# A change to a kernel

A Trainium2 kernel in raw Bass for eight cores. Each change is traced through the code before it is run; then its result is given, and at the end why.

## The inputs

From the reference program:

~~~python
D_MODEL = 1024
BATCH = 1
SEQ = 128
DEPTH = 1
DEC_BATCH = 1
DEC_SEQ = 1024
PAST_LEN = 128
GRID_W = 64
N_ATT_HEADS = 8
ATT_HEAD_DIM = 64
ATT_WIDTH = N_ATT_HEADS * ATT_HEAD_DIM
WIN_ROWS = 8
WIN_COLS = 16
N_ML_HEADS = 4
ML_HEAD_DIM = 128
ML_WIDTH = N_ML_HEADS * ML_HEAD_DIM
MIX_WIDTH = ATT_WIDTH + ML_WIDTH
N_GATES = 4 * N_ML_HEADS
PROJ_WIDTH = 3 * ATT_WIDTH + 4 * ML_WIDTH + N_GATES
ML_CHUNK = 64
D_FF = 2816
CONV_WIDTH = 3
ROPE_THETA = 10000.0
Q_BLOCK = 128
EPS = 1e-6
kernel_name = 'hybrid_natten_mlstm_prefix_dit_step'
_drawn_inputs = setup_inputs
def setup_inputs(seed: int = 0) -> dict:
    key = jax.random.key(seed)
    ks = jax.random.split(key, 26)
    f32 = jnp.float32
    def nrm(k, shape, s=1.0):
        return jax.random.normal(k, shape, f32) * s
    L = DEPTH
    i_bias = nrm(ks[0], (L, 2, 1, N_ML_HEADS), 0.1)
    f_bias = jnp.linspace(3.0, 6.0, N_ML_HEADS, dtype=f32) + nrm(ks[1], (L, 2, 1, N_ML_HEADS), 0.1)
    b_gate = jnp.concatenate([i_bias, f_bias], axis=2).reshape(L, N_GATES)
    return {
        'x_prompt': nrm(ks[2], (BATCH, SEQ, D_MODEL)),
        'x_sample': nrm(ks[3], (DEC_BATCH, DEC_SEQ, D_MODEL)),
        'cache_k': nrm(ks[4], (DEC_BATCH, L, PAST_LEN, N_ATT_HEADS, ATT_HEAD_DIM)),
        'cache_v': nrm(ks[5], (DEC_BATCH, L, PAST_LEN, N_ATT_HEADS, ATT_HEAD_DIM)),
        'state_C': nrm(ks[6], (DEC_BATCH, L, 2, N_ML_HEADS, ML_HEAD_DIM, ML_HEAD_DIM), 0.1),
        'state_n': nrm(ks[7], (DEC_BATCH, L, 2, N_ML_HEADS, ML_HEAD_DIM), 0.1),
        'state_m': nrm(ks[8], (DEC_BATCH, L, 2, N_ML_HEADS), 0.5),
        'c': nrm(ks[9], (DEC_BATCH, D_MODEL)),
        'c_ctx': nrm(ks[10], (D_MODEL,)),
        'w_mod': nrm(ks[11], (L, D_MODEL, 6 * D_MODEL), 0.5 * D_MODEL ** -0.5),
        'b_mod': nrm(ks[12], (L, 6 * D_MODEL), 0.02),
        'norm1_g': 1.0 + nrm(ks[13], (L, D_MODEL), 0.02),
        'norm2_g': 1.0 + nrm(ks[14], (L, D_MODEL), 0.02),
        'w_in': nrm(ks[15], (L, D_MODEL, PROJ_WIDTH), D_MODEL ** -0.5),
        'b_gate': b_gate,
        'q_norm_g': 1.0 + nrm(ks[16], (L, ATT_HEAD_DIM), 0.02),
        'k_norm_g': 1.0 + nrm(ks[17], (L, ATT_HEAD_DIM), 0.02),
        'rpb': nrm(ks[18], (L, N_ATT_HEADS, 2 * WIN_ROWS - 1, 2 * WIN_COLS - 1), 0.1),
        'ml_norm_g': 1.0 + nrm(ks[19], (L, ML_WIDTH), 0.02),
        'w_out': nrm(ks[20], (L, MIX_WIDTH, D_MODEL), MIX_WIDTH ** -0.5),
        'w_up': nrm(ks[21], (L, D_MODEL, 2 * D_FF), D_MODEL ** -0.5),
        'conv_w': nrm(ks[22], (L, CONV_WIDTH, 2 * D_FF), CONV_WIDTH ** -0.5),
        'conv_b': nrm(ks[23], (L, 2 * D_FF), 0.02),
        'w_down': nrm(ks[24], (L, D_FF, D_MODEL), D_FF ** -0.5),
    }
def setup_inputs(seed=0):
    import zlib
    import numpy as np
    out = dict(_drawn_inputs(seed))
    spreads = {}
    factors = {'cache_k': 4.542,
     'cache_v': 3.4,
     'state_C': 8.0,
     'state_n': 8.0,
     'state_m': 8.0,
     'norm2_g': 8.0,
     'q_norm_g': 8.0,
     'k_norm_g': 8.203,
     'rpb': 49.611,
     'ml_norm_g': 25.117,
     'conv_b': 8.0}
    for name, (base, spread) in spreads.items():
        noise = np.random.default_rng([zlib.crc32(name.encode()), seed]).standard_normal(out[name].shape)
        drawn = base * np.exp(spread * noise) if base else spread * noise
        out[name] = __import__('jax').numpy.asarray(drawn.astype(out[name].dtype))
    for name, factor in factors.items():
        out[name] = (out[name] * factor).astype(out[name].dtype)
    return out
~~~

## The kernel

This version passes the check below. Parts that the changes do not touch are left out, as marked.

~~~python
from contextlib import ExitStack
import concourse.bass as bass
from concourse import mybir
F32 = mybir.dt.float32
F32R = mybir.dt.float32r
ALU = mybir.AluOpType
ACT = mybir.ActivationFunctionType
AX = mybir.AxisListType
CORES = 8
P = 128
D = 1024
KT = D // P
CTX = 128
LAT = 1024
GRID_W = 64
GRID_H = LAT // GRID_W
WIN_ROWS, WIN_COLS = 8, 16
AH, AD = 8, 64
# ... lines 19 to 27 left out
BLK = 512
LOG_AND_EXP = "natural_log_exp_and_others"
LATENT_CORES = CORES - 1
STEP = (LAT - 2) // LATENT_CORES
OWN = STEP + 2
NEAR = 5 * P
# ... lines 34 to 37 left out
CTX_AT = OWN - CTX
QT = OWN // 2
KEYS = NEAR + P
# ... lines 41 to 43 left out
DIRS = ((0, 0), (1, RB))
SC1, SH1, G1, SC2, SH2, G2 = range(6)
MOD_BLOCKS = 6 * D // BLK
# ... lines 47 to 54 stand in the diff
        out.extend(("m", b, k) for k in range(KT) for b in blocks)
    def weights(n):
        out.extend(("w", at[0] + i) for i in range(n))
        at[0] += n
    mod(0, 1)
    weights(GATE_N + IN_N // 2)
# ... lines 61 to 75 left out
STREAM = stream_order()
PLACE = {e: n for n, e in enumerate(STREAM)}
SPLITS = sum(1 for e in STREAM if e[0] == "w")
IN_AT = [GATE_N + IN_N * n for n in range(7)]
OUT_AT = GATE_N + 7 * IN_N
# ... lines 81 to 102 stand in the diff
    def __init__(self, eng, sem):
        self.eng, self.sem, self.k = eng, sem, 0
    def wait(self, ins):
        ins.then_inc(self.sem, 1)
        self.k += 1
        self.eng.wait_ge(self.sem, self.k)
class Weights:
# ... lines 110 to 141 stand in the diff
                else:
                    sp.wait_ge(self.mod_used, mod_turn(e[1]) * KT + e[2] + 1)
            sp.dma_start(self.raw_at(2 * q, 2), self.io["stream"][:, 2 * q:2 * q + 2, :]).then_inc(self.raw_in[PAIR_SLOT[q]], 16)
            self.loaded += 1
    def wait_raw(self, eng, e):
        q = PLACE[e] // 2
# ... lines 148 to 184 stand in the diff
    if not first:
        low()
    mm = pe.matmul(out, a[0], b, start=first, stop=last)
    return low() if first else mm
def three(pe, out, a, b, first, last):
    pe.matmul(out, a[0], b[0], start=first, stop=False)
# ... lines 191 to 194 left out
COLS = {}
for _name, _n in (("c", KT), ("b_mod", 6 * KT), ("gains", 2 * KT), ("b_gate", 1), ("qk_gain", 2), ("ml_gain", MH), ("m_init", 1),
                  ("flag", 1), ("edge", 1), ("conv_w", 3 * 2 * FT), ("conv_b", 2 * FT)):
    COLS[_name] = slice(sum(s.stop - s.start for s in COLS.values()), sum(s.stop - s.start for s in COLS.values()) + _n)
# ... lines 199 to 203 left out
def project(nc, io, keep, w, right):
    with ExitStack() as ctx, ExitStack() as far:
        def sb(name, shape, dt=F32):
            return ctx.enter_context(nc.sbuf_tensor(name, shape, dt))
        def ps(name, n):
            return ctx.enter_context(nc.psum_tensor(name, [P, n], F32))
# ... lines 210 to 215 stand in the diff
        keep["v_ml"] = v_ml = space[:, TT * MW:].rearrange("p (t h n) -> p t h n", t=TT, h=MH)
        h_far = far.enter_context(nc.sbuf_tensor("pj_h_far", [P, KT, 2, FAR], F32R, side="right"))
        far.close()
        keep["kT"] = kT = right.enter_context(nc.sbuf_tensor("keysT", [P, HP, KEYS], F32, side="right"))
        keep["v_at"] = v_at = right.enter_context(nc.sbuf_tensor("values", [P, AT, AW], F32, side="right"))
# ... lines 221 to 304 left out
        def _(sp):
            for j in range(4):
                sp.dma_start(xT[:, 2 * j:2 * j + 2, :], io["xT"][:, 2 * j:2 * j + 2, :]).then_inc(x_in[j], 16)
            w.load(sp, PLACE["m", 10, 0] + R)
        @block.gpsimd
        def _(pool):
            link = Links(pool, pool_link)
            def low_far(k):
                pool.wait_ge(far_shifted, k + 1)
                pool.tensor_tensor(h_far[:, k, 1, :], xT[:, k, NEAR:], h_far[:, k, 0, :].bitcast(F32), ALU.subtract).then_inc(h_lo_far, 1)
# ... lines 315 to 318 left out
            pool.wait_ge(w.released, IN_AT[MK] + KT)
            pool.dma_start(kT[:, :, NEAR:], io["cache_kT"]).then_inc(context_in, 16)
            pool.dma_start(v_at[:, NT, :], io["cache_v"]).then_inc(context_in, 16)
            for t in range(NT):
                pool.wait_ge(ak_summed, t + 1)
                link.wait(pool.tensor_scalar(ak_sum[:, t, :], ak_sum[:, t, :], 1.0 / AD, EPS, ALU.mult, ALU.add))
                pool.tensor_tensor(ak_sum[:, t, :], ak_sum[:, t, :], half[:, :], ALU.pow).then_inc(ak_rstd, 1)
            pool.wait_ge(context_in, 32)
        def wait_kv(eng, b, t):
            if t == TT - 1:
                eng.wait_ge(w.released, IN_AT[b] + KT)
            else:
                eng.wait_ge(kv_done, (TT - 1) * (b - MV) + t + 1)
# ... lines 332 to 346 left out
        def wait_tile(eng, b, t, done):
            if t == NT - 1:
                eng.wait_ge(w.released, IN_AT[b] + KT)
            else:
                eng.wait_ge(done, t + 1)
        @block.tensor
        def _(pe):
            def mod_slices(b, ks):
                for k in ks:
                    raw = w.wait_raw(pe, ("m", b, k))
                    pe.matmul(mod_row_bank(b), csilu[:, k:k + 1], raw, start=(k == 0), stop=(k == KT - 1)).then_inc(w.mod_taken, 1)
# ... lines 358 to 432 left out
            first, rest = range(KT // 2), range(KT // 2, KT)
# ... lines 434 to 617 left out
        def _(dve):
# ... lines 619 to 626 left out
            def mod_block(b, ks=range(KT)):
# ... lines 628 to 631 left out
                for k in ks:
                    raw = w.wait_raw(dve, ("m", b, k))
# ... lines 634 to 694 left out
            dve.wait_ge(w.released, GATE_N)
            bias = cols[:, COLS["b_gate"]]
            dve.scalar_tensor_tensor(out=li[:, :], in0=rows[0:RW, :], scalar=bias[0:RW], in1=li[:, :], op0=ALU.add, op1=ALU.add)
            link.wait(dve.tensor_scalar(run[:, :], rows[64:64 + RW, :], bias[64:64 + RW], None, ALU.add))
            dve.scalar_tensor_tensor(out=row_tmp, in0=run[:, :], scalar=-1.0, in1=run[:, :], op0=ALU.mult, op1=ALU.max).then_inc(soft_in, 1)
            dve.wait_ge(soft_out, 1)
            link.wait(dve.scalar_tensor_tensor(out=run[:, :], in0=run[:, :], scalar=0.0, in1=row_tmp, op0=ALU.min, op1=ALU.subtract))
            link.wait(dve.tensor_tensor(lf[:, :], run[:, :], lf[:, :], ALU.mult))
            link.wait(dve.tensor_tensor_scan(run[:, OWN:], lf[:, OWN:], lf[:, OWN:], 0.0, ALU.add, ALU.min))
            dve.tensor_tensor(tiny[:, 1:2], run[:, TOK - 1:TOK], cols[0:RW, COLS["m_init"]], ALU.add)
            link.wait(dve.tensor_tensor(li[:, OWN:], li[:, OWN:], lf[:, OWN:], ALU.subtract))
# ... lines 706 to 710 left out
            dve.tensor_scalar(tiny[:, 3:4], tiny[:, 2:3], -1.0, None, ALU.mult).then_inc(state_m, 1)
# ... lines 712 to 716 left out
            link.wait(dve.tensor_tensor(res[:, 0, :], own[:, 1, :], res[:, 2, :], ALU.subtract))
# ... lines 718 to 762 left out
            def add_own(b, to):
                for c, bank in enumerate(own_banks(b)):
                    dve.wait_ge(own_read, (MQ, MO, AQ).index(b) * 4 + c + 1)
# ... lines 766 to 772 left out
            link.wait(dve.tensor_scalar(q_gain[:, :], cols[:, COLS["qk_gain"]][:, 0:1], AD ** -0.5, None, ALU.mult))
# ... lines 774 to 776 left out
            def scale_ak(t):
# ... lines 778 to 781 left out
                dve.tensor_tensor(heads(ak_norm[t % 2]), heads(token_bank(t)), ak_sum[:, t, :].rearrange("p (h a) -> p h a", a=1).to_broadcast([P, AH, AD]),
                                  ALU.mult).then_inc(ak_scaled, 1)
# ... lines 784 to 790 left out
            link.wait(dve.tensor_tensor(q[:, :, :], q[:, :, :], angles("cos_q", MH), ALU.mult))
            dve.tensor_tensor(flat, flat, q_tmp, ALU.add)
            dve.wait_ge(own_sum, 12)
            dve.tensor_tensor(rms_sq, q_raw, q_raw, ALU.mult).then_inc(rms_in, 1)
# ... lines 795 to 811 left out
UNITS = AH * 2
def mix(nc, io, keep, w):
    with ExitStack() as ctx:
        def sb(name, shape, dt=F32):
            return ctx.enter_context(nc.sbuf_tensor(name, shape, dt))
        def sem(name):
            return ctx.enter_context(nc.semaphore(name))
# ... lines 819 to 824 stand in the diff
        state = sb("mx_state", [P, 2, MH, HD])
        n_rep = [sb(f"mx_n_rep{j}", [P, P]) for j in range(2)]
        k_own = sb("mx_k_own", [P, MH, 2, P])
# ... lines 828 to 835 left out
        bias = [sb(f"mx_bias{j}", [P, KEYS]) for j in range(3)]
# ... lines 837 to 840 left out
        low = sb("mx_low", [P, UNITS])
# ... lines 842 to 877 left out
        summed = sem("mx_summed")
        heads_taken = sem("mx_heads_taken")
        vec_link = sem("mx_vec_link")
# ... lines 881 to 890 stand in the diff
            return big[pair][:, n % 2 * BLK:n % 2 * BLK + width]
        def score_bank(n):
            return (singles if n == 1 else big[n % 2])[0:QT, 0:KEYS]
        @block.sync
        def _(sp):
            def load_bias(n):
                if n >= 3:
                    sp.wait_ge(biased, n - 2)
                sp.dma_start(bias[n % 3][0:QT, :], io["bias"][n]).then_inc(bias_in[n % 3], 16)
            sp.dma_start(causal[:, :, :, :], io["causal"]).then_inc(causal_in, 16)
            sp.dma_start(state[:, :, :, :], io["start"]).then_inc(start_in, 16)
            for n in range(3):
                load_bias(n)
            sp.dma_start(io["new_k"], kT[:, :, 0:OWN]).then_inc(outs, 16)
            sp.dma_start(io["new_v"], v_at[:, 0:2, :]).then_inc(outs, 16)
            sp.dma_start(io["new_m"], keep["m_out"][:, :]).then_inc(outs, 16)
            ahead = PLACE["m", MOD_BLOCKS - 2, 0] + R
            w.load(sp, ahead // 2 * 2)
            sp.wait_ge(state_done, N)
            sp.dma_start(io["new_state"], state[:, :, :, :]).then_inc(outs, 16)
            for n in range(UNITS):
                if n + 3 < UNITS:
                    load_bias(n + 3)
                w.load(sp, (ahead + sum(m < n for m in MOD_AT)) // 2 * 2)
            w.load(sp, (ahead + 2 * KT) // 2 * 2)
            sp.wait_ge(outs, 64)
        @block.gpsimd
        def _(pool):
            for n in range(N):
                if n >= 2:
                    pool.wait_ge(upd_done, n - 1)
# ... lines 922 to 928 stand in the diff
                if n >= 2:
                    pe.wait_ge(bc_read, n - 1)
# ... lines 931 to 963 left out
            def at_scores(n):
# ... lines 965 to 976 left out
                pe.matmul(out[:, BLK:KEYS], q, kT[:, h // 2, BLK:KEYS], start=True, stop=True).then_inc(scored, 1)
# ... lines 978 to 1029 left out
        def _(act):
            link = Links(act, act_link)
            def spread(n):
# ... lines 1033 to 1035 left out
                act.activation(bc[n % 3][:, :], bank(0, n, NR), ACT.Copy).then_inc(bc_read, 1)
# ... lines 1037 to 1039 left out
            def spread_n(n):
# ... lines 1041 to 1043 left out
                act.activation(n_rep[n % 2][:, :], ones[:, :], ACT.Identity, scale=state[:, n % 2, n // 2, MD:HD]).then_inc(n_done, 1)
            for t in range(2):
                act.wait_ge(turned, t + 1)
                act.activation(k_own[:, :, t, :], one[2 + t][:, :].rearrange("p (h n) -> p h n", h=MH), ACT.Copy).then_inc(turned_read, 1)
# ... lines 1048 to 1053 left out
            def exps(n):
                act.wait_ge(biased, n + 1)
                p = prob[n % 3][0:QT, :]
                act.activation(p, p, ACT.Exp, scale=-1.0, bias=low[0:QT, n:n + 1], accum_out=total[0:QT, n:n + 1]).then_inc(expd, 1)
            def take_probs(n):
# ... lines 1059 to 1061 left out
                act.activation(probT[n % 2], one[n % 2][:, 0:AT * QT].rearrange("p (t n) -> p t n", t=AT), ACT.Copy).then_inc(taken, 1)
# ... lines 1063 to 1067 left out
            for n in range(UNITS + 4):
# ... lines 1069 to 1077 left out
                if n == GATED - 2:
                    act.wait_ge(h_sum_read, 2)
                    link.wait(act.activation(den[:, 0, :, :], den[:, 0, :, :], ACT.Ln, scale=1.0 / MD, bias=keep["eps"][:, 0:1]))
                    act.activation(den[:, 0, :, :], den[:, 0, :, :], ACT.Exp, scale=-0.5).then_inc(h_rstd, 1)
                if n == GATED + 1:
                    act.wait_ge(h_out, 1)
                    act.activation(mixed[:, HP:, 0, :], num[:, 1, :, :], ACT.Copy).then_inc(ml_hi, 1)
        @block.vector
        def _(dve):
# ... lines 1087 to 1097 left out
            def queries(n):
                if n >= 2:
                    dve.wait_ge(nd_done, n - 1)
                dve.tensor_tensor(qw[n % 2][:, :], q_ml[:, n // 2, :], bc[n % 3][:, OWN:2 * OWN], ALU.mult).then_inc(qw_done, 1)
            def new_state(n):
# ... lines 1103 to 1106 left out
                dve.scalar_tensor_tensor(out=c, in0=c, scalar=bc[n % 3][:, 3 * OWN:3 * OWN + 1], in1=one[n % 2][:, 0:HD],
                                         op0=ALU.mult, op1=ALU.add).then_inc(state_done, 1)
# ... lines 1109 to 1113 left out
            def take(n):
# ... lines 1115 to 1118 left out
                link.wait(dve.scalar_tensor_tensor(out=d, in0=out[:, OWN:], scalar=-1.0, in1=bc[n % 3][:, 2 * OWN:3 * OWN], op0=ALU.mult, op1=ALU.max))
                link.wait(dve.tensor_tensor(d, d, out[:, OWN:], ALU.max))
                link.wait(dve.reciprocal(d, d))
                dve.tensor_tensor(num[:, r, h, :], out[:, 0:OWN], d, ALU.mult).then_inc(nd_read, 1)
# ... lines 1123 to 1125 left out
            def add_bias(n):
# ... lines 1127 to 1130 left out
                dve.tensor_tensor_reduce(prob[n % 3][0:QT, :], score_bank(n), bias[n % 3][0:QT, :], -1.0, 3e38, ALU.add, ALU.min,
                                         low[0:QT, n:n + 1]).then_inc(biased, 1)
# ... lines 1133 to 1135 left out
            def mod_slice(j):
                b, k = MOD_BLOCKS - 2 + j // KT, j % KT
                raw = w.wait_raw(dve, ("m", b, k))
# ... lines 1139 to 1143 left out
                else:
                    dve.wait_ge(w.mod_used, mod_turn(b) * KT + k)
                    op = dve.scalar_tensor_tensor(out=a, in0=raw, scalar=keep["csilu"][:, k:k + 1], in1=a, op0=ALU.mult, op1=ALU.add)
                op.then_inc(w.mod_used, 1)
# ... lines 1148 to 1158 left out
            for n in range(UNITS + 4):
# ... lines 1160 to 1163 left out
                if n == 4:
                    take_sums(1)
                if 2 <= n <= UNITS + 1:
# ... lines 1167 to 1174 stand in the diff
                if n == GATED:
                    dve.wait_ge(h_rstd, 1)
                    link.wait(dve.tensor_tensor(num[:, 0, :, :], num[:, 0, :, :], den[:, 0, :, :], ALU.mult))
                    for h in range(MH):
                        g = COLS["ml_gain"].start + h
                        op = dve.scalar_tensor_tensor(out=num[:, 1, h, :], in0=num[:, 0, h, :], scalar=cols[:, g:g + 1], in1=keep["o_gate"][:, h, :],
                                                      op0=ALU.mult, op1=ALU.mult)
                    op.then_inc(h_out, 1)
                if n == GATED + 2:
# ... lines 1184 to 1190 stand in the diff
            return ctx.enter_context(nc.semaphore(name))
        w.grow(nc, ctx)
        cols, modc, mixed = keep["cols"], keep["mod"], keep["mix"]
        xo = sb("fi_x", [P, KT, OWN])
        x1 = sb("fi_x1", [P, KT, OWN])
        sq = xn = y = sb("fi_y", [P, KT, OWN])
        rstd = sb("fi_rstd", [P, OWN])
        gain = sb("fi_gain", [P, KT])
        h2 = sb("fi_h2", [P, KT, 2, OWN], F32R)
# ... lines 1200 to 1205 stand in the diff
        heads_turned = sem("fi_heads_turned")
        heads_hi = sem("fi_heads_hi")
        heads_lo = sem("fi_heads_lo")
        x_in = sem("fi_x_in")
        x1_done = sem("fi_x1_done")
        squared = sem("fi_squared")
        g2_out = sem("fi_g2_out")
        g2_read = sem("fi_g2_read")
        summed = sem("fi_summed")
        rstd_done = sem("fi_rstd_done")
# ... lines 1216 to 1221 stand in the diff
        conv_done = sem("fi_conv_done")
        silu_done = sem("fi_silu_done")
        g_done = sem("fi_g_done")
# ... lines 1225 to 1228 left out
        x1_cols = sem("fi_x1_cols")
# ... lines 1230 to 1232 left out
        block = ctx.enter_context(nc.Block())
        U = UP_BLOCKS
        HALF = KT // 2
        def out_slices(b):
# ... lines 1237 to 1248 stand in the diff
            w.load(sp, len(STREAM))
            for first, end in ((0, 4), (4, 7), (7, KT)):
                sp.wait_ge(y_done, end)
                sp.dma_start(io["y"][:, first:end, :], y[:, first:end, :]).then_inc(y_out, 16)
            sp.wait_ge(y_out, 48)
        @block.gpsimd
        def _(pool):
# ... lines 1256 to 1269 stand in the diff
                at = slice(c * P, c * P + P)
                return pair(pe, out[:, c, 0:2 * OWN], w.parts(i, at), x, first, last)
            for half in range(2):
# ... lines 1273 to 1275 left out
            def by_columns(out, slices, xs, first, done):
                for c in range(4):
                    for n, i in enumerate(slices):
# ... lines 1279 to 1281 left out
                        if c == 3:
                            mm.then_inc(w.released, 1)
                    if c < 3:
                        mm.then_inc(done, 1)
            for n, i in enumerate(out_slices(0)):
# ... lines 1287 to 1291 left out
                mm.then_inc(w.released, 1)
# ... lines 1293 to 1297 left out
            for j in range(KT):
                mm = pe.matmul(banks[1][:, 0, j:j + 1], keep["mod_acc"][j // 4][:, j % 4 * P:(j % 4 + 1) * P], keep["ones"][:, 0:1], start=True, stop=True)
            mm.then_inc(g2_out, 1)
            for b in range(U):
                if b == 1:
                    pe.wait_ge(g2_read, 1)
                if b >= 2:
# ... lines 1305 to 1315 stand in the diff
                rest = FT - KT if d else FT
                for f in range(rest):
                    i = DOWN_AT + d * FT + f
# ... lines 1319 to 1323 left out
                    mm.then_inc(w.released, 1)
            by_columns(banks[(U + 1) % 2], range(SPLITS - KT, SPLITS), lambda n: g[:, rest + n, :, :], False, y_cols)
        @block.scalar
        def _(act):
            link = Links(act, act_link)
            def square(k):
                act.wait_ge(x1_done, k + 1)
                act.activation(sq[:, k, :], x1[:, k, :], ACT.Square).then_inc(squared, 1)
# ... lines 1332 to 1342 stand in the diff
            link.wait(act.activation(rstd[:, :], banks[0][:, 0, 0:OWN], ACT.Ln, scale=1.0 / D, bias=keep["eps"][:, 0:1]))
            act.activation(rstd[:, :], rstd[:, :], ACT.Exp, scale=-0.5).then_inc(rstd_done, 1)
            for k in range(KT):
# ... lines 1346 to 1352 stand in the diff
                    act.wait_ge(u_done, b - 1)
                act.activation(lows[b % 2][:, :, :], banks[b % 2][:, :, OWN:2 * OWN], ACT.Copy).then_inc(lows_read, 1)
            def centre(b):
# ... lines 1356 to 1358 left out
                for c in range(4):
# ... lines 1360 to 1362 left out
                    act.activation(conv[b % 2][:, c, :], u[b % 2][:, c, :], ACT.Identity, scale=cols[:, tap:tap + 1], bias=cols[:, off:off + 1])\
# ... lines 1364 to 1366 left out
                act.activation(conv[b % 2][:, 0:2, :], conv[b % 2][:, 0:2, :], ACT.Silu).then_inc(silu_done, 1)
            def high_g(b):
                act.wait_ge(g_done, b + 1)
# ... lines 1370 to 1383 stand in the diff
            def gated(out, tiles, acc, gate, done, x):
                for part in range(2):
                    for j in tiles:
                        m = mod_at(gate, j)
                        op = dve.scalar_tensor_tensor(out=out[:, j, :], in0=acc[:, j % 4, part * OWN:(part + 1) * OWN], scalar=modc[:, m:m + 1],
                                                      in1=(out if part else x)[:, j, :], op0=ALU.mult, op1=ALU.add)
# ... lines 1390 to 1393 left out
            def gated_by_columns(out, acc, gate, done, x, cols_done, end, beside=lambda k: None):
                for c in range(4):
                    dve.wait_ge(*((cols_done, c + 1) if c < 3 else (w.released, end)))
                    gated(out, [4 + c], acc, gate, done, x)
                    beside(4 + c)
            dve.scalar_tensor_tensor(out=gain[:, :], in0=modc[:, SC2 * KT:(SC2 + 1) * KT], scalar=1.0, in1=cols[:, COLS["gains"]][:, KT:2 * KT],
                                     op0=ALU.add, op1=ALU.mult)
            for half in range(2):
                at = slice(half * QT, (half + 1) * QT)
# ... lines 1403 to 1412 stand in the diff
                m = SH2 * KT + k
# ... lines 1414 to 1419 stand in the diff
                dve.scalar_tensor_tensor(out=xn[:, k, :], in0=x1[:, k, :], scalar=gain[:, k:k + 1], in1=rstd[:, :], op0=ALU.mult, op1=ALU.mult)\
                   .then_inc(x_scaled, 1)
                if k:
                    low_h2(k - 1)
            low_h2(KT - 1)
# ... lines 1425 to 1431 stand in the diff
                    dve.wait_ge(conv_done, 4 * (b - 1))
                dve.tensor_tensor(u[b % 2][:, :, :], banks[b % 2][:, :, 0:OWN], lows[b % 2][:, :, :], ALU.add).then_inc(u_done, 1)
            def sides(b):
                to, x = conv[b % 2], u[b % 2]
                for c in range(4):
                    tap = COLS["conv_w"].start + 3 * ((c // 2) * FT + 2 * b + c % 2)
# ... lines 1438 to 1441 left out
                for c in range(4):
                    tap = COLS["conv_w"].start + 3 * ((c // 2) * FT + 2 * b + c % 2)
                    dve.scalar_tensor_tensor(out=to[:, c, 0:OWN - 1], in0=x[:, c, 1:OWN], scalar=cols[:, tap + 2:tap + 3], in1=to[:, c, 0:OWN - 1],
                                             op0=ALU.mult, op1=ALU.add).then_inc(conv_done, 1)
            def gate(b):
# ... lines 1447 to 1450 left out
                dve.tensor_tensor(gx[b % 2][:, :, :], conv[b % 2][:, 0:2, :], conv[b % 2][:, 2:4, :], ALU.mult).then_inc(g_done, 1)
            for b in range(U):
# ... lines 1453 to 1463 stand in the diff
            gated_by_columns(y, banks[(U + 1) % 2], G2, y_done, x1, y_cols, SPLITS)
def first_slot(core):
    return STEP * core
def token_lists(core):
# ... lines 1468 to 1470 left out
    lo, hi = LAT, 0
    for q in range(a, e):
# ... lines 1473 to 1475 left out
        lo, hi = min(lo, rs * GRID_W + cs), max(hi, (rs + WIN_ROWS - 1) * GRID_W + cs + WIN_COLS)
    lo, hi = min(lo, a), max(hi, e)
    assert hi - lo <= NEAR
    more = NEAR - (hi - lo)
    lo, more = lo - min(more, lo), more - min(more, lo)
    hi += more
    before, after = np.arange(a - 1, -1, -1), np.arange(e, LAT)
    nb, na = a - lo, hi - e
    return np.concatenate([np.arange(a, e), before[:nb], after[:na], before[nb:], after[na:]])
def core_constants(core):
# ... lines 1486 to 1489 left out
    at = np.arange(TOK)
# ... lines 1491 to 1509 left out
    pairs = np.kron(np.eye(2, dtype=f), np.ones((AD, AD), f))
# ... lines 1511 to 1529 left out
        at = np.nonzero((kr >= rs) & (kr < rs + WIN_ROWS) & (kc >= cs) & (kc < cs + WIN_COLS))
# ... lines 1531 to 1535 left out
def lay_out(inp):
# ... lines 1537 to 1543 left out
    order = (1, 0, 2, 4, 3, 5)
# ... lines 1545 to 1550 left out
    for place, first in ((0, 0), (RB, 2 * MH), (64, MH), (64 + RB, 3 * MH)):
# ... lines 1552 to 1572 left out
    for core in range(CORES):
# ... lines 1574 to 1576 left out
        else:
            x = np.zeros((TOK, D), f)
            ctx = a["x_prompt"][0]
            x[CTX_AT:OWN], x[OWN:OWN + CTX], x[OWN + CTX:OWN + 2 * CTX] = ctx, ctx[::-1], ctx
        xT = np.ascontiguousarray(x.T.reshape(KT, P, TOK).transpose(1, 0, 2))
        cols = np.concatenate([by_partition(a["c"][0] if latent else a["c_ctx"]), b_mod, gains, b_gate, qk, by_partition(a["ml_norm_g"][0]),
# ... lines 1583 to 1589 left out
def program(nc, io):
    with ExitStack() as ctx, ExitStack() as right:
        keep = {}
        def keeping(name, shape, dt=F32, to=ctx):
            keep[name] = to.enter_context(nc.sbuf_tensor("keep_" + name, shape, dt))
# ... lines 1595 to 1611 left out
def kernel(**inputs):
# ... lines 1613 to 1632 left out
    ctx = got[LATENT_CORES]
# ... lines 1634 to 1638 left out
~~~

## The check

Each version is built for the chip and then run in the instruction-level simulator with its race detector on. The run must end, and the outputs must be finite and agree with the reference within bounds. A version can fail by a data race, a semaphore race, a deadlock, NaN or inf, wrong values, a read of memory that it has not written, or a refusal by the build. The simulator fills memory that was never written with NaN and refuses most reads of bytes that still belong to an earlier tile.

## Change 1, to the kernel above

~~~diff
--- before.py
+++ after.py
@@ -47,8 +47,9 @@
 GATE_N, IN_N, UP_BLOCKS, DOWN_N = 2, KT, 2 * FF // BLK, FT
 MV, MK, MQ, MO, AQ, AK, AV = range(7)
 MOD_ON_TENSOR = (1, 3)
-S, S_LATE = 9, 19
-R, R_LATE = 12, 18
+S, S_MIX, S_END = 9, 10, 14
+R, R_END = 12, 26
+WHOLE = (KT - 2, KT - 1)
 def stream_order():
     out, at = [], [0]
     def mod(*blocks):
@@ -81,22 +82,32 @@
 UP_AT = OUT_AT + 2 * KT
 OUT_ORDER = [*range(HP, KT), *range(HP)]
 DOWN_AT = UP_AT + UP_BLOCKS * KT
-SPLIT_LATE = OUT_AT + S
-RAW_LATE = (PLACE["w", SPLIT_LATE] + R) // 2 * 2
-def slots(first, later, change, n):
-    order = list(range(first, later)) + [(change + j) % first for j in range(first)]
-    return [i % first if i < change else order[(i - change) % later] for i in range(n)]
-SPLIT_SLOT = slots(S, S_LATE, SPLIT_LATE, SPLITS)
-PAIR_SLOT = slots(R // 2, R_LATE // 2, RAW_LATE // 2, (len(STREAM) + 1) // 2)
+def pair_slots(pairs, grow):
+    slot, before, fresh, oldest, made = [], [], [], [], 0
+    for q in range(pairs):
+        for at, n in grow:
+            if q == at:
+                fresh.extend(range(made, n))
+                made = n
+        before.append(None if fresh else oldest.pop(0))
+        slot.append(fresh.pop(0) if fresh else slot[before[q]])
+        oldest.append(q)
+    return slot, before
+def whole(i):
+    return UP_AT <= i < DOWN_AT and (i - UP_AT) % KT in WHOLE
+LATE_PAIRS = [i for i in range(OUT_AT, SPLITS, 2) if not whole(i)]
+def late_turn(i):
+    return LATE_PAIRS.index(i - i % 2)
+RAW_END = (PLACE["w", OUT_AT + S_MIX] + R) // 2
+PAIR_SLOT, PAIR_BEFORE = pair_slots((len(STREAM) + 1) // 2, ((0, R // 2), (RAW_END, R_END // 2)))
+LATE_SLOT, LATE_BEFORE = pair_slots(len(LATE_PAIRS), ((0, S_MIX // 2), (S_MIX // 2, S_END // 2)))
 def mod_at(part, k):
     return k // 4 * 2 * 4 + part * 4 + k % 4 if part in (SC1, SH1) else part * KT + k
 MOD_ON_VECTOR = [b for b in range(MOD_BLOCKS) if b not in MOD_ON_TENSOR]
 def mod_turn(b):
     return (MOD_ON_TENSOR if b in MOD_ON_TENSOR else MOD_ON_VECTOR).index(b)
-def high_on_vector(i):
-    return OUT_AT <= i < SPLIT_LATE or i >= SPLIT_LATE and i % 8 in (2, 6)
-def low_on_pool(i):
-    return OUT_AT <= i < SPLIT_LATE or i % 2 == 1 and (i >= OUT_AT or i < GATE_N + KT)
+def early_on_pool(i):
+    return i % 2 == 1 and i < GATE_N + KT
 def count(which, i, value=True):
     return sum(1 for j in range(i + 1) if which(j) == value)
 class Links:
@@ -110,32 +121,45 @@
     def __init__(self, nc, ctx, io):
         self.io = io
         self.raw = ctx.enter_context(nc.sbuf_tensor("raw_slices", [P, R, BLK], F32))
+        sem = lambda name: ctx.enter_context(nc.semaphore(name))
+        self.raw_in = [sem(f"raw_in{j}") for j in range(R_END // 2)]
+        self.mod_used, self.mod_taken = sem("mod_used"), sem("mod_taken")
+        self.hi_act = sem("hi_act")
+        self.lo_dve, self.lo_pool = sem("lo_dve"), sem("lo_pool")
+        self.late_hi, self.late_lo = sem("late_hi"), sem("late_lo")
+        self.released = sem("released")
+        self.more = ExitStack()
+        self.loaded = 0
+    def early(self, nc, ctx):
         self.hi = ctx.enter_context(nc.sbuf_tensor("high_slices", [P, S, BLK], F32R))
         self.lo = ctx.enter_context(nc.sbuf_tensor("low_slices", [P, S, BLK], F32R))
-        sem = lambda name: ctx.enter_context(nc.semaphore(name))
-        self.raw_in = [sem(f"raw_in{j}") for j in range(R_LATE // 2)]
-        self.mod_used, self.mod_taken = sem("mod_used"), sem("mod_taken")
-        self.hi_act, self.hi_dve = sem("hi_act"), sem("hi_dve")
-        self.lo_dve, self.lo_pool = sem("lo_dve"), sem("lo_pool")
-        self.released = sem("released")
-        self.loaded = 0
+    def late(self, nc):
+        more = self.more.enter_context
+        self.late_parts = [[more(nc.sbuf_tensor(name, [P, S_MIX, BLK], F32R)) for name in ("late_high_slices", "late_low_slices")]]
     def grow(self, nc, ctx):
-        self.raw_more = ctx.enter_context(nc.sbuf_tensor("more_raw_slices", [P, R_LATE - R, BLK], F32))
-        self.hi_more = ctx.enter_context(nc.sbuf_tensor("more_high_slices", [P, S_LATE - S, BLK], F32R))
-        self.lo_more = ctx.enter_context(nc.sbuf_tensor("more_low_slices", [P, S_LATE - S, BLK], F32R))
+        self.raw_more = ctx.enter_context(nc.sbuf_tensor("more_raw_slices", [P, R_END - R, BLK], F32))
+        self.late_parts.append([ctx.enter_context(nc.sbuf_tensor(name, [P, S_END - S_MIX, BLK], F32R)) for name in ("more_high_slices", "more_low_slices")])
     def raw_at(self, place, n=1):
         at = 2 * PAIR_SLOT[place // 2] + place % 2
         ring, at = (self.raw, at) if at < R else (self.raw_more, at - R)
         return ring[:, at:at + n, :] if n > 1 else ring[:, at, :]
+    def late_pair(self, q):
+        at = 2 * LATE_SLOT[q]
+        (hi, lo), at = (self.late_parts[0], at) if at < S_MIX else (self.late_parts[1], at - S_MIX)
+        return hi[:, at:at + 2, :], lo[:, at:at + 2, :]
     def parts(self, i, cols=slice(0, BLK)):
-        at = SPLIT_SLOT[i]
-        return (self.hi[:, at, cols], self.lo[:, at, cols]) if at < S else (self.hi_more[:, at - S, cols], self.lo_more[:, at - S, cols])
+        if i < OUT_AT:
+            return self.hi[:, i % S, cols], self.lo[:, i % S, cols]
+        hi, lo = self.late_pair(late_turn(i))
+        return hi[:, i % 2, cols], lo[:, i % 2, cols]
     def load(self, sp, until):
         while 2 * self.loaded < min(until, len(STREAM)):
             q = self.loaded
-            before = 2 * q - (R if 2 * q < RAW_LATE else R_LATE)
-            for e in STREAM[max(before, 0):max(before + 2, 0)]:
-                if e[0] == "w":
+            before = PAIR_BEFORE[q]
+            for e in [] if before is None else STREAM[2 * before:2 * before + 2]:
+                if e[0] == "w" and whole(e[1]):
+                    sp.wait_ge(self.released, e[1] + 1)
+                elif e[0] == "w":
                     self.wait_low(sp, e[1])
                 elif e[1] in MOD_ON_TENSOR:
                     sp.wait_ge(self.mod_taken, mod_turn(e[1]) * KT + e[2] + 1)
@@ -148,37 +172,42 @@
         eng.wait_ge(self.raw_in[PAIR_SLOT[q]], 16 * PAIR_SLOT[:q + 1].count(PAIR_SLOT[q]))
         return self.raw_at(PLACE[e])
     def wait_low(self, eng, i):
-        pool = low_on_pool(i)
-        eng.wait_ge(self.lo_pool if pool else self.lo_dve, count(low_on_pool, i, pool))
-    def high(self, eng, i):
-        raw = self.wait_raw(eng, ("w", i))
-        before = i - (S if i < SPLIT_LATE else S_LATE)
-        if before >= 0:
-            eng.wait_ge(self.released, before + 1)
-        if high_on_vector(i):
-            eng.tensor_copy(self.parts(i)[0], raw).then_inc(self.hi_dve, 1)
+        if i >= OUT_AT:
+            eng.wait_ge(self.late_lo, late_turn(i) + 1)
         else:
-            eng.activation(self.parts(i)[0], raw, ACT.Copy).then_inc(self.hi_act, 1)
-    def low(self, eng, i):
-        vec = high_on_vector(i)
-        eng.wait_ge(self.hi_dve if vec else self.hi_act, count(high_on_vector, i, vec))
-        hi, lo = self.parts(i)
-        eng.tensor_tensor(lo, self.raw_at(PLACE["w", i]), hi.bitcast(F32), ALU.subtract)\
-           .then_inc(self.lo_pool if low_on_pool(i) else self.lo_dve, 1)
+            pool = early_on_pool(i)
+            eng.wait_ge(self.lo_pool if pool else self.lo_dve, count(early_on_pool, i, pool))
     def act(self, act, slices):
         for i in slices:
-            if not high_on_vector(i):
-                self.high(act, i)
+            raw = self.wait_raw(act, ("w", i))
+            if i >= S:
+                act.wait_ge(self.released, i - S + 1)
+            act.activation(self.parts(i)[0], raw, ACT.Copy).then_inc(self.hi_act, 1)
+    def low(self, eng, i):
+        eng.wait_ge(self.hi_act, i + 1)
+        hi, lo = self.parts(i)
+        return eng.tensor_tensor(lo, self.raw_at(PLACE["w", i]), hi.bitcast(F32), ALU.subtract)
     def dve(self, dve, slices):
         for i in slices:
-            if high_on_vector(i):
-                self.high(dve, i)
-            if not low_on_pool(i):
-                self.low(dve, i)
+            if not early_on_pool(i):
+                self.low(dve, i).then_inc(self.lo_dve, 1)
     def pool(self, pool, slices):
         for i in slices:
-            if low_on_pool(i):
-                self.low(pool, i)
+            if early_on_pool(i):
+                self.low(pool, i).then_inc(self.lo_pool, 1)
+    def wait_late(self, eng, q):
+        self.wait_raw(eng, ("w", LATE_PAIRS[q]))
+        if LATE_BEFORE[q] is not None:
+            eng.wait_ge(self.released, LATE_PAIRS[LATE_BEFORE[q]] + 2)
+        return self.late_pair(q)[0], self.raw_at(PLACE["w", LATE_PAIRS[q]], 2)
+    def late_act(self, act, pairs):
+        for q in pairs:
+            act.activation(*self.wait_late(act, q), ACT.Copy).then_inc(self.late_hi, 1)
+    def late_low(self, eng, pairs):
+        for q in pairs:
+            eng.wait_ge(self.late_hi, q + 1)
+            hi, lo = self.late_pair(q)
+            eng.tensor_tensor(lo, self.raw_at(PLACE["w", LATE_PAIRS[q]], 2), hi.bitcast(F32), ALU.subtract).then_inc(self.late_lo, 1)
 def pair(pe, out, a, b, first, last):
     n = out.shape[1] // 2
     low = lambda: pe.matmul(out[:, 0:n], a[1], b[:, 0, :], start=False, stop=False)
@@ -210,6 +239,7 @@
         def sem(name):
             return ctx.enter_context(nc.semaphore(name))
         cols, mats, modc = keep["cols"], keep["mats"], keep["mod"]
+        w.early(nc, ctx)
         space = right.enter_context(nc.sbuf_tensor("tokens", [P, TT * (MW + MH * HD)], F32, side="right"))
         xT = space[:, 0:KT * TOK].rearrange("p (k n) -> p k n", k=KT)
         keep["k_ml"] = k_ml = space[:, 0:TT * MW].rearrange("p (t n) -> p t n", t=TT)
@@ -819,6 +849,7 @@
         cols, mats, ones, pick = keep["cols"], keep["mats"], keep["ones"], keep["pick"]
         ident = mats[:, MATS["ident"]]
         k_ml, v_ml, q_ml, kT, v_at, qT, rows, w_cols = (keep[n] for n in ("k_ml", "v_ml", "q_ml", "kT", "v_at", "qT", "rows", "w_cols"))
+        w.late(nc)
         mixed = keep["mix"]
         NR = 3 * OWN + 2
         causal = sb("mx_causal", [P, 2, 2, OWN])
@@ -881,10 +912,10 @@
         act_link = sem("mx_act_link")
         block = ctx.enter_context(nc.Block())
         N = 2 * MH
-        PRE = range(OUT_AT, OUT_AT + S)
+        PRE = range(S_MIX // 2)
         GATED = 9
         MOD_AT = [*range(2, KT + 2), *range(GATED + 1, GATED + 1 + KT)]
-        PRE_FROM = 10
+        PRE_TURNS = (11, 12, 13, 15, 17)
         def row(n):
             return DIRS[n % 2][1] + n // 2
         def bank(pair, n, width):
@@ -922,7 +953,7 @@
                 h, r = n // 2, row(n)
                 pool.tensor_tensor(kw[n % 2][:, :, :], k_ml[:, 1:TT, h * MD:(h + 1) * MD],
                                    w_cols[:, 0:TT - 1, r:r + 1].to_broadcast([P, TT - 1, MD]), ALU.mult).then_inc(kw_done, 1)
-            w.pool(pool, PRE)
+            w.late_low(pool, PRE)
         @block.tensor
         def _(pe):
             def spread(n):
@@ -1167,8 +1198,8 @@
                     invert(n - 2)
                 if n in MOD_AT:
                     mod_slice(MOD_AT.index(n))
-                if PRE_FROM <= n < PRE_FROM + S:
-                    w.dve(dve, [PRE[n - PRE_FROM]])
+                if n in PRE_TURNS:
+                    dve.tensor_copy(*w.wait_late(dve, PRE_TURNS.index(n))).then_inc(w.late_hi, 1)
                 if n == 0:
                     dve.wait_ge(nd_read, N)
                     dve.tensor_tensor(num[:, 0, :, :], num[:, 0, :, :], num[:, 1, :, :], ALU.add).then_inc(both, 1)
@@ -1184,7 +1215,7 @@
                     dve.wait_ge(ml_hi, 1)
                     dve.tensor_tensor(mixed[:, HP:, 1, :], num[:, 1, :, :], mixed[:, HP:, 0, :].bitcast(F32), ALU.subtract)
 def finish(nc, io, keep, w):
-    with ExitStack() as ctx:
+    with w.more, ExitStack() as ctx:
         def sb(name, shape, dt=F32):
             return ctx.enter_context(nc.sbuf_tensor(name, shape, dt))
         def sem(name):
@@ -1200,6 +1231,7 @@
         lows = [sb(f"fi_lows{j}", [P, 4, OWN]) for j in range(2)]
         u = [sb(f"fi_u{j}", [P, 4, OWN]) for j in range(2)]
         conv = [sb(f"fi_conv{j}", [P, 4, OWN]) for j in range(2)]
+        h2_whole = sb("fi_h2_whole", [P, len(WHOLE), OWN])
         gx = [sb(f"fi_gx{j}", [P, 2, OWN]) for j in range(2)]
         g = sb("fi_g", [P, FT, 2, OWN], F32R)
         banks = [ctx.enter_context(nc.psum_tensor(f"fi_acc{j}", [P, 4, BLK], F32)) for j in range(2)]
@@ -1216,6 +1248,7 @@
         x_scaled = sem("fi_x_scaled")
         h2_hi = sem("fi_h2_hi")
         h2_lo = sem("fi_h2_lo")
+        h2_set = sem("fi_h2_set")
         lows_read = sem("fi_lows_read")
         u_done = sem("fi_u_done")
         centred = sem("fi_centred")
@@ -1237,12 +1270,10 @@
             return range(OUT_AT + b * KT, OUT_AT + (b + 1) * KT)
         def turned_bank(half):
             return banks[1][:, half, 0:HP * QT].rearrange("p (h n) -> p h n", h=HP)
-        def next_slices(b):
-            return range(UP_AT + (b + 2) * KT, UP_AT + (b + 3) * KT)
-        LATE = range(UP_AT + (U + 2) * KT, SPLITS)
-        EARLY = range(OUT_AT + S, UP_AT + 2 * KT)
-        def after_column(k):
-            return EARLY[KT + 2 * (k - HALF):KT + 2 * (k - HALF + 1)] if HALF <= k < KT - 2 else []
+        def next_pairs(b):
+            return [late_turn(i) for i in range(UP_AT + (b + 2) * KT, UP_AT + (b + 3) * KT, 2) if not whole(i)]
+        EARLY = [*range(S_MIX // 2, late_turn(UP_AT)), *next_pairs(-2), *next_pairs(-1)]
+        LATE = range(late_turn(DOWN_AT + 2 * KT), len(LATE_PAIRS))
         @block.sync
         def _(sp):
             sp.dma_start(xo[:, :, :], io["x_own"]).then_inc(x_in, 16)
@@ -1256,14 +1287,8 @@
             def low_g(b):
                 pool.wait_ge(g_hi, b + 1)
                 pool.tensor_tensor(g[:, 2 * b:2 * b + 2, 1, :], gx[b % 2][:, :, :], g[:, 2 * b:2 * b + 2, 0, :].bitcast(F32), ALU.subtract).then_inc(g_lo, 1)
-            w.pool(pool, EARLY)
             for b in range(U):
-                w.pool(pool, next_slices(b)[:HALF])
-                if b:
-                    low_g(b - 1)
-                w.pool(pool, next_slices(b)[HALF:])
-            low_g(U - 1)
-            w.pool(pool, LATE)
+                low_g(b)
         @block.tensor
         def _(pe):
             def rank(out, i, c, x, first, last):
@@ -1305,11 +1330,16 @@
                     pe.wait_ge(u_done, b - 1)
                 for k in range(KT):
                     i = UP_AT + b * KT + k
-                    w.wait_low(pe, i)
                     if b == 0:
                         pe.wait_ge(h2_lo, k + 1)
-                    for c in range(4):
-                        mm = rank(banks[b % 2], i, c, h2[:, k, :, :], k == 0, k == KT - 1)
+                    if whole(i):
+                        raw = w.wait_raw(pe, ("w", i))
+                        for c in range(4):
+                            mm = pe.matmul(banks[b % 2][:, c, 0:OWN], raw[:, c * P:(c + 1) * P], h2_whole[:, WHOLE.index(k), :], start=False, stop=(k == KT - 1))
+                    else:
+                        w.wait_low(pe, i)
+                        for c in range(4):
+                            mm = rank(banks[b % 2], i, c, h2[:, k, :, :], k == 0, False)
                     mm.then_inc(w.released, 1)
             for d in range(2):
                 pe.wait_ge(u_done, U - 1 + d)
@@ -1332,11 +1362,10 @@
             for half in range(2):
                 act.wait_ge(heads_turned, half + 1)
                 act.activation(mixed[:, 0:HP, 0, half * QT:(half + 1) * QT], turned_bank(half), ACT.Copy).then_inc(heads_hi, 1)
-            w.act(act, EARLY[:KT])
+            w.late_act(act, EARLY[:6])
             for k in range(HALF):
                 square(k)
             act.preload_act_table_set("natural_log")
-            w.act(act, EARLY[KT:2 * KT - 2])
             for k in range(HALF, KT):
                 square(k)
             act.wait_ge(summed, 1)
@@ -1346,7 +1375,9 @@
                 m = SH2 * KT + k
                 act.wait_ge(x_scaled, k + 1)
                 act.activation(h2[:, k, 0, :], xn[:, k, :], ACT.Identity, bias=modc[:, m:m + 1]).then_inc(h2_hi, 1)
-            w.act(act, EARLY[2 * KT - 2:])
+                if k in WHOLE:
+                    act.activation(h2_whole[:, WHOLE.index(k), :], xn[:, k, :], ACT.Identity, bias=modc[:, m:m + 1]).then_inc(h2_set, 1)
+            w.late_act(act, EARLY[6:])
             def take_lows(b):
                 act.wait_ge(w.released, UP_AT + (b + 1) * KT)
                 if b >= 2:
@@ -1370,14 +1401,14 @@
                 act.activation(g[:, 2 * b:2 * b + 2, 0, :], gx[b % 2][:, :, :], ACT.Copy).then_inc(g_hi, 1)
             for b in range(U):
                 take_lows(b)
-                w.act(act, next_slices(b)[:HALF])
+                w.late_act(act, next_pairs(b)[:1])
                 if b:
                     high_g(b - 1)
                 centre(b)
-                w.act(act, next_slices(b)[HALF:])
+                w.late_act(act, next_pairs(b)[1:])
                 silu(b)
             high_g(U - 1)
-            w.act(act, LATE)
+            w.late_act(act, LATE)
         @block.vector
         def _(dve):
             link = Links(dve, vec_link)
@@ -1403,10 +1434,11 @@
                 dve.wait_ge(heads_hi, half + 1)
                 dve.tensor_tensor(mixed[:, 0:HP, 1, at], turned_bank(half), mixed[:, 0:HP, 0, at].bitcast(F32), ALU.subtract).then_inc(heads_lo, 1)
             dve.wait_ge(x_in, 16)
-            w.dve(dve, EARLY[:KT])
+            w.late_low(dve, EARLY[:4])
             dve.wait_ge(w.released, OUT_AT + KT)
             gated(x1, range(4), banks[0], G1, x1_done, xo)
-            gated_by_columns(x1, banks[1], G1, x1_done, xo, x1_cols, OUT_AT + 2 * KT, lambda k: w.dve(dve, after_column(k)))
+            w.late_low(dve, EARLY[4:6])
+            gated_by_columns(x1, banks[1], G1, x1_done, xo, x1_cols, OUT_AT + 2 * KT)
             dve.wait_ge(x1_done, KT)
             dve.wait_ge(rstd_done, 1)
             def low_h2(k):
@@ -1414,6 +1446,10 @@
                 dve.wait_ge(h2_hi, k + 1)
                 link.wait(dve.scalar_tensor_tensor(out=h2[:, k, 1, :], in0=xn[:, k, :], scalar=modc[:, m:m + 1], in1=h2[:, k, 0, :].bitcast(F32),
                                                    op0=ALU.add, op1=ALU.subtract))
+                if k in WHOLE:
+                    dve.wait_ge(h2_set, WHOLE.index(k) + 1)
+                    pad = h2_whole[:, WHOLE.index(k), CTX_AT - 1:CTX_AT]
+                    dve.tensor_scalar(pad, pad, cols[:, COLS["edge"]], None, ALU.mult)
                 pad = h2[:, k, :, CTX_AT - 1:CTX_AT]
                 dve.tensor_scalar(pad, pad.bitcast(F32), cols[:, COLS["edge"]], None, ALU.mult).then_inc(h2_lo, 1)
             for k in range(KT):
@@ -1425,7 +1461,7 @@
             dve.wait_ge(g2_out, 1)
             at = slice(G2 * KT, (G2 + 1) * KT)
             dve.tensor_tensor(modc[:, at], banks[1][:, 0, 0:KT], cols[:, COLS["b_mod"]][:, at], ALU.add).then_inc(g2_read, 1)
-            w.dve(dve, EARLY[KT + 4:])
+            w.late_low(dve, EARLY[6:])
             def add_lows(b):
                 dve.wait_ge(lows_read, b + 1)
                 if b >= 2:
@@ -1453,11 +1489,11 @@
                 add_lows(b)
                 if b:
                     gate(b - 1)
-                w.dve(dve, next_slices(b)[:HALF])
+                w.late_low(dve, next_pairs(b)[:2])
                 sides(b)
-                w.dve(dve, next_slices(b)[HALF:])
+                w.late_low(dve, next_pairs(b)[2:])
             gate(U - 1)
-            w.dve(dve, LATE)
+            w.late_low(dve, LATE)
             dve.wait_ge(w.released, DOWN_AT + FT)
             dve.wait_ge(g2_read, 1)
             gated(y, range(4), banks[U % 2], G2, y_done, x1)
~~~

### Trace

**Step 1. Hunks in order.**
- Constants: S=9 early slots, late ring 10 then 14, raw ring 12 then 26, `WHOLE`=(6,7).
- `pair_slots`, `LATE_PAIRS`, `PAIR_BEFORE` and `LATE_BEFORE` replace the slot arithmetic.
- `Weights`: `early`, `late`, `more`; semaphores `late_hi`, `late_lo`; `hi_dve` goes.
- `project` calls `w.early`; `mix` calls `w.late`.
- `mix`: five pair conversions at `PRE_TURNS`, low parts on Pool.
- `finish`: `w.more` is closed here; new `h2_whole`, `h2_set`; up slices k=6,7 are multiplied raw in fp32; conversions go by pairs, the low parts on DVE, and Pool keeps only `low_g`.

**Step 2. Numbers and tables.** OWN=148, KT=8, FT=22, UP_BLOCKS=11. OUT_AT=2+56=58, UP_AT=74, DOWN_AT=162, SPLITS=206. Late pairs: 8 out, 33 up (three per block), 22 down, 63 in all. `LATE_SLOT` is q%7; `LATE_BEFORE` is None for q<7, then q-7. `raw_at(...,2)` needs an even place. Mod blocks contribute multiples of 8, so an even w index keeps an even place. Write B for the place of slice 58. RAW_END=B/2+11. Pairs B/2+6..+10 reuse pairs B/2+0..+4, +11..+17 are fresh slots 6..12, and +18 reuses +5. `raw_in` has 13 semaphores for 13 slots, and the FIFO `oldest` hands out a 13-pair ring from there.

**Step 3. Is `raw_more` touched before `grow`?** The last load in `mix` is `(ahead + 2 * KT) // 2 * 2`. If blocks 10 and 11 lie directly before slice 58 (those stream lines are left out, but `mod_slice` consumes in that order), that is B+12, below B+22. So `raw_more` is first used in `finish`, after `w.grow`.

**Step 4. Early slices.** For i<58 the old code used slot i%9, ACT high parts, and Pool for odd i<10. `early`, `act`, `low` and `early_on_pool` give the same waits (`hi_act` i+1, `released` i-8). Unchanged behaviour.

**Step 5. Allocation.** `late` allocates before any printed `mx_` tensor and outlives them, so frees stay last-in first-out; `with w.more, ExitStack() as ctx` frees `ctx` first. In `finish`, old rings: 36+24+12+40=112 KiB; new: 24+28+40+16=108 KiB plus 1184 bytes, smaller. In `mix`, 36 becomes 40 KiB, growth of 4 KiB; the total cannot be formed because many tensors are left out. That stays an open risk.

**Step 6. Do the `PRE_TURNS` deadlock against SP?** With `ahead`=B-4, SP at n loads to B-4+(n-2), rounded down. Pair 0 is loaded at n=8, behind biased 9 and mod slices j=4,5 (DVE n=6,7); DVE needs it at n=11. Pair 1: SP n=10, behind biased 11; needed at 12. Pair 2: SP n=12, behind biased 13; needed at 13. Pair 3: SP n=14, with no bias load and j=10,11 (n=12,13); needed at 15. Pair 4: SP n=15 reaches only B+8, so the closing load brings it, after j=12,13 (n=14,15); needed at 17. Each load depends only on earlier DVE turns, given that `add_bias(n)` runs at turn n (that line is left out). Pool's `late_low(pool, PRE)` waits for `late_hi` 1..5, which DVE increments. No cycle.

**Step 7. Start of `finish`.** EARLY is 5..13. ACT takes 5..10: 5,6 free, 7 waits `released` 60, 8 waits 62, 9 waits 64, 10 waits 66. PE's out block 0 uses pairs 0..3 and the heads; DVE gives `heads_lo` before its `late_low`, and ACT gives `heads_hi` before its own. DVE then does 5..8, waits 66, `gated`, then 9,10. Out block 1 uses pairs 4..7, ready by then. ACT reaches the squares after pair 10, which needs nothing from `x1`. It closes.

**Step 8. Does the up loop deadlock?** ACT at b: `take_lows(b)` proves block b released. It converts pairs 8+3(b+2)+{0,1,2}, whose predecessors are the last pair of block b-1 and the first two of block b: released. DVE's `late_low(...[:2])` precedes `sides(b)` and needs ACT's second pair, which follows `centre(b)`; `centre` needs `u_done`, incremented by `add_lows(b)` earlier. ACT's `high_g(b-1)` needs `gate(b-1)`, also earlier on DVE. At b=10, pair 48 waits for pair 41: `released` 164. PE reaches it with `u_done` 10, the low part of pair 41 and g of block 0, all long done. LATE, 49..62, follows `high_g(10)`; the final by-column group holds pairs 59..62, four of seven slots. Raw loads reuse pairs 13 back, from three or four blocks earlier. No cycle appears.

**Step 9. `h2_whole` ordering.** ACT writes it and increments `h2_set`; DVE waits `h2_set`, scales the pad, then issues the `h2` pad with `then_inc(h2_lo, 1)`. PE waits `h2_lo` k+1. Only the second DVE operation increments. VectorE is a strict FIFO, as the Trainium skill's PSUM page says, and the next operation starts once the pipe empties, as its VectorE page describes; that page's warning concerns a same-engine consumer, whereas here the consumer is PE behind a later operation's completion. ACT's read of `xn` precedes `h2_set`, so the later write of `y` on the same bytes is ordered. All 148 columns are written before the pad.

**Step 10. PSUM arithmetic.** Each c has its own bank. k=0 clears the bits and fills columns 0:296; k=1..5 add. The raw matmul, `start=False`, adds the full product into 0:148, where the bits are set. Columns 148:296 then hold only the k<6 low terms, which is right because `h2_whole` is not split. Does their missing `stop` matter? On the chip it does not: the Trainium skill's PSUM page says `last_mm` has no observable effect on hardware and that hardware allows synchronised reads of partial sums. Both raw operands are fp32 in SBUF, 128 by 128 and 128 by 148; legal.

**Step 11. Semaphores.** `late_hi` is raised by DVE five times, then by ACT; `late_lo` by Pool five times, then by DVE. They change hands between two `nc.Block`s, whose boundary already has to separate the reused memory. Raw slots of whole pairs are refilled only after `released` e+1, which PE's last matmul of the slice raises after its `raw_in` wait. Converted pairs are refilled after `late_lo`, which follows `late_hi` and the raw wait. Late high slots wait `LATE_PAIRS[before] + 2`, covering both slices; the low write inherits that through `late_hi`.

**Step 12. Weighing.** No fault was found. The riskiest new access is PE's read of `h2_whole` and raw slices, closed by `pe.wait_ge(h2_lo, k + 1)` and `sp.wait_ge(self.released, e[1] + 1)`. What remains open is 4 KiB more in `mix`, whose total is not visible. The forecast is that the version passes.

Verdict before the run: it passes the check (chance of passing: 79 in 100).

### Result

The version passed the check. It also gave the right result on a Trainium2 chip.

## Why change 1 passed

A near version deadlocked:

~~~text
DeadlockException: Deadlock detected!
simulate(): machine quiescent with 9 timeline(s) still parked — deadlock:
  Core 0: DVE waits for SP, SP waits for DVE.
  Core 0: DVE is stuck at I-3464 (TensorCopy, kernel.py:1202): raw_in3 (Sem103) is 208 and must be >= 224. SP I-2438 (DMACopy, kernel.py:168) would add 16, but SP is stuck at it; 5 more instructions would add to it.
  Core 0: SP is stuck at I-2438 (DMACopy, kernel.py:168): mod_used (Sem113) is 77 and must be >= 78. DVE I-3473 (TensorScalarPtr, kernel.py:1177) would add 1, but comes 6 instructions after I-3464, where DVE is stuck; 2 more instructions would add to it.
[cut]
~~~

From that version to this one:

~~~diff
--- before.py
+++ after.py
@@ -916,5 +916,5 @@
         GATED = 9
         MOD_AT = [*range(2, KT + 2), *range(GATED + 1, GATED + 1 + KT)]
-        PRE_FROM = 10
+        PRE_TURNS = (11, 12, 13, 15, 17)
         def row(n):
             return DIRS[n % 2][1] + n // 2
@@ -1199,6 +1199,6 @@
                 if n in MOD_AT:
                     mod_slice(MOD_AT.index(n))
-                if PRE_FROM <= n < PRE_FROM + len(PRE):
-                    dve.tensor_copy(*w.wait_late(dve, n - PRE_FROM)).then_inc(w.late_hi, 1)
+                if n in PRE_TURNS:
+                    dve.tensor_copy(*w.wait_late(dve, PRE_TURNS.index(n))).then_inc(w.late_hi, 1)
                 if n == 0:
                     dve.wait_ge(nd_read, N)
~~~

It holds because the five Vector copies fall behind the mod slices that free their raw slots. The risk is a cycle: DVE waits for raw data, SP waits for DVE's `mod_used` before refilling.

`PRE_TURNS = (11, 12, 13, 15, 17)` keeps it open. Pair 4 refills the slot of mod slices j=12,13. `MOD_AT` puts j=13 at turn 15, so a copy at turn 17 comes after it. Pair 3 needs j=10,11 (turns 12, 13) and is copied at 15; for pairs 0 to 2 the freeing mod slices (last at turns 7, 9 and 11) likewise come before the copies at 11, 12 and 13.

The near version copied pair 4 at `n - PRE_FROM` = 4, so n=14. Its message fits: `mod_used` stands at 77 = 64 + 13, so j=0..12 are done, through turn 14. SP needs 78, which is j=13. DVE, stuck at the `TensorCopy`, would issue that `TensorScalarPtr` six instructions later. `raw_in3` at 208 instead of 224 is the missing fourteenth fill of that slot.

The rule is from code and message: DVE issues in order, so a copy may not precede the DVE instruction whose increment its DMA awaits. No run of the near version on a chip is shown.

The trace in hindsight. The forecast was right, and step 6 decided it: "brings it, after j=12,13 (n=14,15); needed at 17" is exact.

Step 8 is false in "It converts pairs 8+3(b+2)+{0,1,2}" for the last two blocks: `next_pairs(9)` is 41 to 44 and `next_pairs(10)` 45 to 48, four each. Its conclusion stands; pair 48 does wait for 164.

Step 9's "next operation starts once the pipe empties" omits that the Vector page lets an op that is not held start earlier. The ordering argument is thus thinner than stated.

Step 5 left the `mix` space total open; the passing build settles it. Step 6 rests on `add_bias(n)` at turn n and step 3 on the stream order, both in lines left out.

To carry over. When work that reads a DMA ring moves onto the in-order engine that also frees the ring's older entries, check for each turn that the freeing instruction of the slot's previous entry is issued before the new read.
